# A change to a kernel

A Trainium2 kernel in raw Bass. Each change is traced through the code before it is run; then its result is given, and at the end why.

## The inputs

From the reference program:

~~~python
D_MODEL = 1024
BATCH = 1
SEQ = 256
DEPTH = 2
N_MIXERS = 2
N_CONV = (DEPTH + 1) // 2
N_ATTN = DEPTH // 2
CONV_WIDTH = 31
N_HEADS = 8
HEAD_DIM = D_MODEL // (2 * N_HEADS)
V_DIM = 2 * HEAD_DIM
Q_BLOCK = 128
NUM_BUCKETS = 32
MAX_EXACT = NUM_BUCKETS // 2
MAX_DISTANCE = 128
D_FF = int(math.ceil(8 * D_MODEL / 3 / 256) * 256)
PLE_DIM = 256
EPS = 1e-6
DEPTH_2 = 1
CHUNK = 64
SGU_BLOCK = 128
D_A = 1024
A_GROUPS = 8
A_GROUP_DIM = D_A // A_GROUPS
D_B = 1024
POOL_WINDOWS = (2, 4, 8, 16)
B_GROUPS = len(POOL_WINDOWS)
B_GROUP_DIM = D_B // B_GROUPS
D_C = 1024
CONV_WIDTH_2 = 3
N_BRANCH = 3
SPLIT_SIZES = (D_A, D_A, D_A, D_B, D_B, D_C, D_C, D_C, D_C, N_BRANCH * D_MODEL)
N_IN = sum(SPLIT_SIZES)
SPLIT_OFFSETS = tuple(int(o) for o in np.cumsum(SPLIT_SIZES)[:-1])
RMS_EPS = 1e-6
LN_EPS = 1e-5
_drawn_inputs = setup_inputs
def setup_inputs(seed=0):
    out = dict(first_inputs(seed))
    for name, value in second_inputs(seed + 1).items():
        if name != "x":
            out[name + "_2"] = value
    return out
def setup_inputs(seed=0):
    import zlib
    import numpy as np
    out = dict(_drawn_inputs(seed))
    spreads = {}
    factors = {'conv_b_pw1': 3.064,
     'conv_ln_b': 3.394,
     'attn_q_norm_g': 2.681,
     'attn_k_norm_g': 2.743,
     'attn_lambda_k2': 4.135,
     'ple_norm_g': 5.14,
     'sgu_ln_g_2': 8.0,
     'sgu_ln_b_2': 48.807,
     'sgu_b_2': 8.0,
     'pool_b_2': 8.0,
     'pool_scale_2': 3.62,
     'conv_b_2': 50.073,
     'attn_lambda_k1': 2.856}
    for name, (base, spread) in spreads.items():
        noise = np.random.default_rng([zlib.crc32(name.encode()), seed]).standard_normal(out[name].shape)
        drawn = base * np.exp(spread * noise) if base else spread * noise
        out[name] = __import__('jax').numpy.asarray(drawn.astype(out[name].dtype))
    for name, factor in factors.items():
        out[name] = (out[name] * factor).astype(out[name].dtype)
    return out
~~~

## The kernel

This version passes the check below. Parts that the changes do not touch are left out, as marked.

~~~python
import math
from contextlib import ExitStack
import numpy as np
import concourse.bass as bass
from concourse import mybir
F32 = mybir.dt.float32
F32R = mybir.dt.float32r
I32 = mybir.dt.int32
ALU = mybir.AluOpType
ACT = mybir.ActivationFunctionType
AX = mybir.AxisListType.X
P = 128
SEQ, D = 256, 1024
TT = SEQ // P
KB = D // P
# ... lines 16 to 18 left out
HEADS = 8
HD = 64
NBUCKET = 32
EPS = 1e-6
LN_EPS_2 = 1e-5
LAMBDA_INIT = 0.8 - 0.6 * math.exp(-0.3)
NEG = -1e30
WINDOWS = (2, 4, 8, 16)
HALF = 2048
RAW, SPLIT = 4, 3
GU = DFF // 256
# ... lines 30 to 36 left out
G, NPIECE = {}, 0
for _name, _n in STREAM:
    G[_name] = NPIECE
# ... lines 40 to 58 left out
def build(nc, ws, x_tok, p_feat, par, rows, lam_rows, rel, onehot, sgu_w, pool_m, toep, u_scr, out):
    ctx = ExitStack()
    with ctx:
        def sb(name, shape, dt=F32):
            return ctx.enter_context(nc.sbuf_tensor(name, shape, dt))
        def sem(name):
            return ctx.enter_context(nc.semaphore(name))
        raw = sb("raw", [P, RAW, HALF])
        w_hi = sb("w_hi", [P, SPLIT, HALF], F32R)
        w_lo = sb("w_lo", [P, SPLIT, HALF], F32R)
        h = sb("h", [P, TT, D])
        x_hi = sb("x_hi", [P, KB, SEQ], F32R)
        x_lo = sb("x_lo", [P, KB, SEQ], F32R)
# ... lines 72 to 74 left out
        ident = sb("ident", [P, P])
        ones = sb("ones", [P, P])
        st = sb("st", [P, 96])
        st2 = sb("st2", [P, 64])
        p_t1 = sb("p_t1", [P, 2, SEQ])
        lam_t = sb("lam_t", [P, 4, HD])
        rel_t = sb("rel_t", [NBUCKET, HEADS])
        onehot_t = sb("onehot_t", [NBUCKET, 384])
        bias_row = sb("bias_row", [HEADS, 384])
        NA = 17664
        arena = sb("arena", [P, NA])
        banks = [ctx.enter_context(nc.psum_tensor(f"bank{b}", [P, 512], F32)) for b in range(8)]
# ... lines 87 to 96 left out
        x_s = view(4336, TT, D)
# ... lines 98 to 108 left out
        p_t0 = view(9456, 2, SEQ)
# ... lines 110 to 162 left out
        hi_done, lo_done, w_used = sem("hi_done"), sem("lo_done"), sem("w_used")
# ... lines 164 to 167 left out
        def S(name):
            if name not in ev:
                ev[name] = sem(name)
            return ev[name]
        def lo_ready(eng, g):
            if g == 0:
                eng.wait_ge(S("first_lo_b"), 1)
            elif g in POOL_LO:
                eng.wait_ge(S("lo_pool"), POOL_LO.index(g) + 1)
            else:
                eng.wait_ge(lo_done, g - len([p for p in POOL_LO if p < g]))
        def staged(key):
            return stage_x[:, job_no[key], :] if key[0] == "x" else stage[:, job_no[key] % 2, :]
        def col(name, i=0, n=1):
            return prm[:, PCOL[name] + i:PCOL[name] + i + n]
        filled = {}
        jobs = {}
        job_no = {}
        block = ctx.enter_context(nc.Block())
        @block.sync
        def _(sp):
# ... lines 189 to 191 left out
            sp.dma_start(raw[:, 0, 0:D], ws[0][:, 0:D]).then_inc(S("raw_first"), 16)
            sp.dma_start(raw[:, 0, D:HALF], ws[0][:, D:HALF]).then_inc(raw_loaded[0], 16)
            for g in range(1, NPIECE):
# ... lines 195 to 198 left out
                sp.dma_start(raw[:, g % RAW, :], ws[g]).then_inc(raw_loaded[g % RAW], 16)
# ... lines 200 to 209 left out
        def _(pe):
            released = [None] * 8
            frees = [0] * 8
            count = {"filled": 0, "gain": 0}
            def begin(b):
                if released[b]:
                    pe.wait_ge(*released[b])
            def end(key, b, ins, piece=None, release=None):
                if release is None:
                    frees[b] += 1
                    release = (bank_free[b], frees[b])
                if piece is None:
                    ins.then_inc(pe_filled, 1)
                    count["filled"] += 1
                    filled[key] = (pe_filled, count["filled"], b, release)
                else:
                    ins.then_inc(w_used, 1)
                    filled[key] = (w_used, piece + 1, b, release)
                released[b] = release
            def mm3(dst, s_hi, s_lo, m_hi, m_lo, first, last):
                pe.matmul(dst, s_hi, m_hi, start=first, stop=False)
                pe.matmul(dst, s_hi, m_lo, start=False, stop=False)
                return pe.matmul(dst, s_lo, m_hi, start=False, stop=last)
            def tok(ap, k, t):
                return ap[:, k, t * P:(t + 1) * P]
            def wait_job(*keys):
                for key in keys:
                    pe.wait_ge(*jobs[key])
# ... lines 238 to 259 left out
            def transpose_job(key, src, wait, gain, direct=False):
                pe.wait_ge(*wait)
                n = job_no[key] = len(job_no)
                b = 2 + n % 2
                begin(b)
                for k in range(4):
                    ins = pe.transpose(banks[b][:, k * P:(k + 1) * P], src[:, k * P:(k + 1) * P], ident[:, :])
                if gain:
                    count["gain"] += 1
                    jobs[key] = (S("x_split"), count["gain"])
                end(("tr",) + key, b, ins, release=jobs[key] if direct else None)
                if not gain:
                    jobs[key] = released[b]
# ... lines 273 to 284 left out
            def projection_part(layer, g, b, t, n):
                begin(b)
                for k in range(2):
                    c = slice(k * D + n * 512, k * D + (n + 1) * 512)
                    ins = mm3(banks[b][:, :], tok(z_hi, KB - 2 + k, t), tok(z_lo, KB - 2 + k, t),
                              w_hi[:, g % SPLIT, c], w_lo[:, g % SPLIT, c], k == 0, k == 1)
                end(("proj", layer, t, n), b, ins, g if t == 1 and n == 1 else None)
            def projection(layer, g, bank, between=None):
                pe.wait_ge(S("p_split"), layer + 1)
                lo_ready(pe, g)
                for t in range(TT):
                    for n in range(2):
# ... lines 297 to 302 stand in the diff
                for c in range(2):
                    for k in range(KB):
                        if ready and c == 0 and k % 4 == 0:
                            ready(k // 4)
                        w = slice(k * 256 + c * P, k * 256 + (c + 1) * P)
                        ins = mm3(banks[b][:, c * SEQ:(c + 1) * SEQ], w_hi[:, g % SPLIT, w], w_lo[:, g % SPLIT, w],
                                  x_hi[:, k, :], x_lo[:, k, :], k == 0, k == KB - 1)
                end(key, b, ins, g, release)
# ... lines 311 to 314 left out
            def ffn(layer, m):
                g0 = G[f"ffn{layer}"]
                def hidden_job(i):
                    n = job_no[("hid", layer, i)] = len(job_no)
                    b = 2 + n % 2
                    begin(b)
# ... lines 321 to 353 left out
                for i in range(GU):
                    token_chunk(("gu", layer, i), g0 + gu_at(i), x_hi, x_lo, ready=ready_from(m) if i == 0 else None,
                                release=lambda t: (S("hidden"), 2 * (GU * layer + i) + t + 1),
# ... lines 357 to 361 left out
            def ple(layer, m):
                g0 = G[f"ple{layer}"]
                token_chunk(("ple", layer, 0), g0, x_hi, x_lo, ready=ready_from(m), hooks=later(m, 1))
                token_chunk(("ple", layer, 1), g0 + 2, x_hi, x_lo, between=lambda: h_jobs(m + 1, 0))
            def keep_warm(times, b):
                begin(b)
                for _ in range(times):
                    pe.transpose(banks[b][:, 0:P], ident[:, :], ident[:, :])
            def keep_busy(times, b):
                begin(b)
# ... lines 372 to 403 stand in the diff
                i, b = f - CONV_PE, (5, 2, 3, 5)[f - CONV_PE]
                pe.wait_ge(S("taps_built"), i + 1)
                pe.wait_ge(S(f"ld_u{i % 3}"), 64 * (i // 3 + 1))
                begin(b)
                for q in range(ROUNDS):
                    for j in range(QUADS):
                        ins = pe.matmul(banks[b][j * LANE:(j + 1) * LANE, 0:SEQ], taps_of[:, i, q, j, :],
                                        u_rows[i % 3][:, j, 4 * q:4 * q + SEQ], start=q == 0, stop=q == ROUNDS - 1)
                end(("conv", f), b, ins, release=(S("conv_pe"), i + 1))
            def mean_of(f, last=False):
# ... lines 414 to 417 left out
                ins = pe.matmul(banks[0][:, 0:SEQ], inv_d, y[:, f, :], start=False, stop=last)
                if last:
                    end("mean", 0, ins, release=(S("centred"), 4))
            for f in (0, 4, 1, 5, 2, 6):
                pw1(f)
# ... lines 423 to 450 left out
            for t, b in enumerate((3, 2)):
                end(("var", t), b, pe.matmul(banks[b][:, 0:1], y_sums[:, t * P:(t + 1) * P], one_32nd, start=True, stop=True),
                    release=(S("y_var"), t + 1))
# ... lines 454 to 642 left out
            for n in range(2):
                token_chunk(("wout", n), G["wout"] + 2 * n, x_hi, x_lo, ready=job_ready("merged") if n == 0 else None,
                            hooks={(0, 0): [y_jobs("merged", merged, 1)]} if n == 0 else {},
                            release=h_release(6, n))
        def take(eng, key):
            s, v, b, _ = filled[key]
            eng.wait_ge(s, v)
            return banks[b], bank_free[b]
        def freed(eng, key):
            eng.wait_ge(*filled[key][3])
        @block.gpsimd
        def _(pool):
            n = [0]
            def link(ins):
                n[0] += 1
                ins.then_inc(pool_step, 1)
                pool.wait_ge(pool_step, n[0])
            link(pool.memset(ident[:, :], 0.0))
            pool.affine_select(out=ident[:, :], in_=ident[:, :], compare_op=ALU.not_equal, fill=1.0, base=0,
                               pattern=[[-1, P]], channel_multiplier=1).then_inc(S("consts"), 1)
            pool.memset(ones[:, :], 1.0).then_inc(S("consts"), 1)
            pool.memset(inv_d, 1.0 / D).then_inc(S("consts"), 1)
            pool.memset(u_pad[:, :, TAPS - 1 + SEQ:PADDED], 0.0)
            pool.memset(u_pad[:, :, 0:TAPS - 1], 0.0).then_inc(S("consts"), 1)
# ... lines 667 to 675 stand in the diff
                                   lanes.unsqueeze(1).to_broadcast([P, ROUNDS * QUADS, LANE]),
                                   prm[:, at:at + ROUNDS * QUADS].unsqueeze(2).to_broadcast([P, ROUNDS * QUADS, LANE]),
                                   ALU.mult).then_inc(S("taps_built"), 1)
            def low(g):
                pool.wait_ge(hi_done, g + 1)
                pool.tensor_tensor(w_lo[:, g % SPLIT, :], raw[:, g % RAW, :], w_hi[:, g % SPLIT, :].bitcast(F32),
# ... lines 682 to 694 stand in the diff
            low(4)
            build_taps(0)
            low(5)
            build_taps(1)
            pool.wait_ge(S("p_hi"), 1)
            pool.tensor_tensor(z_lo[:, KB - 2:KB, :], p_t0, z_hi[:, KB - 2:KB, :].bitcast(F32), ALU.subtract) \
# ... lines 701 to 707 left out
            pool.wait_ge(S("conv"), 2)
            link(pool.tensor_tensor(y_part, y[:, 0, :], y[:, 1, :], ALU.add))
            pool.wait_ge(S("conv_pe"), 1)
            link(pool.tensor_tensor(y_part, y_part, y[:, 4, :], ALU.add))
            low(9)
            pool.wait_ge(S("conv"), 3)
            pool.tensor_tensor(y_part, y_part, y[:, 2, :], ALU.add).then_inc(S("y_part"), 1)
            low(10)
            pool.wait_ge(S("ld_b2"), 16)
            pool.wait_ge(S("x_scaled_1"), 1)
            pool.wait_ge(S("x_scaled"), 1)
            for n_ in range(2):
                for t in range(TT):
                    c = slice(n_ * 512, (n_ + 1) * 512)
                    pool.tensor_tensor(h[:, t, c], h[:, t, c], row_b2[:, c], ALU.add).then_inc(S("h_biased"), 1)
            pool.wait_ge(S("bias_row"), 2)
            pool.wait_ge(S("ld_u0"), 128)
            pool.dma_start(toep, bias_row[:, :].unsqueeze(1).to_broadcast([HEADS, P, 384])).then_inc(S("toep_out"), 16)
            pool.memset(one_32nd, 1.0 / LANE).then_inc(S("one_32nd"), 1)
            pool.wait_ge(S("y_var"), 2)
            pool.tensor_tensor(st[:, 84:86], st[:, 82:84], st2[:, 56:58], ALU.pow).then_inc(S("y_r"), 1)
            pool.wait_ge(S("h_done"), 4)
            pool.wait_ge(S("toep_out"), 16)
            pool.dma_start(toep_t[:, :, 0:SEQ], bass.AP(toep.tensor, P - 1, [[383, P], [P * 384, HEADS], [1, SEQ]])) \
                .then_inc(S("ld_toep"), 16)
            pool.dma_start(toep_t[:, :, SEQ:384], bass.AP(toep.tensor, 2 * P - 1, [[383, P], [P * 384, HEADS], [1, P]])) \
                .then_inc(S("ld_toep"), 16)
            def h_factor(m):
                pool.wait_ge(S("h_ss"), 4 * m + 4)
                c = 4 * (m % 2)
                link(pool.tensor_tensor(st[:, 8:10], st[:, c:c + 2], st[:, c + 2:c + 4], ALU.add))
                link(pool.tensor_scalar(st2[:, 58:60], st[:, 8:10], 1.0 / D, EPS, ALU.mult, ALU.add))
                pool.tensor_tensor(st2[:, 2 * m:2 * m + 2], st2[:, 58:60], st2[:, 56:58], ALU.pow).then_inc(S("r_done"), 1)
# ... lines 741 to 744 left out
            for n_ in range(4):
# ... lines 746 to 748 left out
                pool.tensor_tensor(st2[:, c], qk_v, st2[:, 56:57].to_broadcast([P, 16]), ALU.pow).then_inc(S("qk_r"), 1)
            for n_ in range(2):
# ... lines 751 to 753 left out
                pool.tensor_tensor(st2[:, c], st2[:, c], st2[:, 56:57].to_broadcast([P, 8]), ALU.pow).then_inc(S("o_r"), 1)
# ... lines 755 to 764 left out
            pool.memset(sgu_t[HD:P, :, 0:HD], 0.0).then_inc(S("sgu_masked"), 1)
# ... lines 766 to 776 left out
            for t in range(TT):
                pool.wait_ge(S("h_ss"), 27 + t)
                link(pool.tensor_tensor(st[:, 8 + t:9 + t], st2[:, 58 + t:59 + t], st[:, 2 + t:3 + t], ALU.add))
                pool.tensor_tensor(st2[:, 12 + t:13 + t], st[:, 8 + t:9 + t], st2[:, 56:57], ALU.pow).then_inc(S("out_r"), 1)
        @block.scalar
        def _(act):
            fed = [0]
            def feed(to):
                while fed[0] <= min(to, NPIECE - 1):
                    g = fed[0]
                    act.wait_ge(raw_loaded[g % RAW], 16 * (g // RAW + 1))
                    if g >= SPLIT:
                        act.wait_ge(w_used, g - SPLIT + 1)
                    act.activation(w_hi[:, g % SPLIT, :], raw[:, g % RAW, :], ACT.Copy).then_inc(hi_done, 1)
                    fed[0] += 1
# ... lines 792 to 798 left out
            def split_hi(key, dst, k0, w):
                freed(act, ("tr",) + key)
                src = staged(key).rearrange("p (k c) -> p k c", k=4)
                act.activation(dst[:, k0:k0 + 4, w], src, ACT.Copy).then_inc(S("t_hi"), 1)
            def h_split(m, n):
                for t in range(TT):
                    split_hi((m, n, t), x_hi, 4 * n, slice(t * P, (t + 1) * P))
            def scaled_hi(m, n, t, gname):
                bank, _ = take(act, ("tr", m, n, t))
                for k in range(4):
                    ins = act.activation(x_hi[:, 4 * n + k, t * P:(t + 1) * P], bank[:, k * P:(k + 1) * P], ACT.Copy,
                                         scale=col(gname, 4 * n + k))
                ins.then_inc(S("t_hi"), 1)
# ... lines 812 to 821 left out
            def plain_hi(key, dst, k0, w):
                bank, _ = take(act, ("tr",) + key)
                src = bank[:, :].rearrange("p (k c) -> p k c", k=4)
                act.activation(dst[:, k0:k0 + 4, w], src, ACT.Copy).then_inc(S("t_hi"), 1)
            def ffn(layer, m, gname):
                g0 = G[f"ffn{layer}"]
                def hidden_hi(i):
                    bank, _ = take(act, ("tr", "hid", layer, i))
                    k0 = (2 * i) % KB
                    act.activation(z_hi[:, k0:k0 + 2, :], bank[:, :].rearrange("p (k s) -> p k s", k=2),
                                   ACT.Copy).then_inc(S("t_hi"), 1)
                for i in range(GU):
# ... lines 834 to 840 left out
                    for t in range(TT):
# ... lines 842 to 844 left out
                        act.activation(silu_t[:, t, :], bank[:, 0:256], ACT.Silu,
                                       scale=st2[:, 2 * m + t:2 * m + t + 1]).then_inc(S("silu"), 1)
# ... lines 847 to 862 left out
            def ple(layer, m):
                g0 = G[f"ple{layer}"]
                for n in range(2):
# ... lines 866 to 870 left out
                    for t in range(TT):
# ... lines 872 to 876 left out
                        act.activation(gate_t[:, t, :], bank[:, :], ACT.Sigmoid,
                                       scale=st2[:, 2 * m + t:2 * m + t + 1]).then_inc(free, 1)
                h_stats(m + 1, 1)
                split_hi((m + 1, 1, 0), x_hi, 4, slice(0, P))
                feed(g0 + 6)
                split_hi((m + 1, 1, 1), x_hi, 4, slice(P, 2 * P))
            def p_split(layer):
                act.wait_ge(S(f"ld_p{layer}"), 16)
                act.activation(z_hi[:, KB - 2:KB, :], p_t1[:, :, :] if layer else p_t0, ACT.Copy).then_inc(S("p_hi"), 1)
            def proj_copy(layer):
                for t in range(TT):
                    for n in range(2):
                        bank, free = take(act, ("proj", layer, t, n))
                        act.activation(pp[:, t, n * 512:(n + 1) * 512], bank[:, :], ACT.Copy).then_inc(free, 1)
            act.wait_ge(S("consts"), 1)
            table(ACT.Sigmoid)
            for t in range(TT):
                act.wait_ge(S(f"ld_h{t}"), 16)
# ... lines 895 to 912 stand in the diff
                if q >= 2:
                    act.wait_ge(S("u"), q - 1)
                src = bank[:, SEQ:2 * SEQ] if q else banks[5][:, 0:SEQ]
                act.activation(sig[:, q % 2, :], src, ACT.Sigmoid, bias=col("b_g", f)).then_inc(S("sig"), 1)
            def conv_out(f):
                bank, _ = take(act, ("conv", f))
                act.activation(y[:, f, :], bank[:, 0:SEQ], ACT.Identity, bias=col("dw_b", f)).then_inc(S("conv_pe"), 1)
# ... lines 920 to 923 left out
            def spread(f):
                i = f - CONV_PE
                act.wait_ge(S("u_out"), 16 * (i + 1))
                if i >= 3:
                    take(act, ("conv", f - 3))
                for t0 in range(4):
                    act.dma_start(u_rows[i % 3][t0 * LANE:(t0 + 1) * LANE, :, :],
# ... lines 931 to 936 stand in the diff
            feed(4)
            spread(4)
            p_split(0)
            sigmoid(1)
            feed(5)
            sigmoid(5)
# ... lines 943 to 965 left out
            for t, n_ in ((0, 0), (0, 1)):
                bank, free = take(act, ("proj", 0, t, n_))
                act.activation(pp[:, t, n_ * 512:(n_ + 1) * 512], bank[:, :], ACT.Copy).then_inc(free, 1)
            for i, (f0, f1) in enumerate(BLOCKS):
# ... lines 970 to 976 left out
                act.activation(z_hi[:, f0:f1, :], v_f[:, f0:f1, :], ACT.Copy).then_inc(S("v_hi"), 1)
            feed(G["pw2"] + 2)
            for t, n_ in ((1, 0), (1, 1)):
                bank, free = take(act, ("proj", 0, t, n_))
                act.activation(pp[:, t, n_ * 512:(n_ + 1) * 512], bank[:, :], ACT.Copy).then_inc(free, 1)
# ... lines 982 to 991 left out
            act.activation(st[:, 90:92], st[:, 88:90], ACT.Exp).then_inc(S("lam_exp"), 1)
# ... lines 993 to 996 left out
            def qk_evac(hg, i, between=None):
                for t in range(TT):
# ... lines 999 to 1003 left out
                    act.activation(qk_t[:, i, t, :], bank[:, :], ACT.Copy, scale=st2[:, 4 + t:5 + t]).then_inc(free, 1)
# ... lines 1005 to 1009 left out
            def qk_features(hg, i):
                for t in range(TT):
# ... lines 1012 to 1014 left out
                    act.activation((q_f, k_f)[i][:, :, t * P:(t + 1) * P],
                                   bank[:, :].rearrange("p (j s) -> p j s", j=4), ACT.Copy,
                                   scale=st[:, 92 + i:93 + i]).then_inc(free, 1)
            def exps(hd):
                act.wait_ge(S("lg_read"), 2 * hd + 2)
                v, c0 = lg[hd % 2], 4 * (hd % 2)
                for lo, w, c in ((0, SEQ, 2), (SEQ, SEQ, 3), (2 * SEQ, P, 0), (2 * SEQ + P, P, 1)):
                    ins = act.activation(v[:, lo:lo + w], v[:, lo:lo + w], ACT.Exp, scale=-1.0,
                                         bias=st[:, 64 + c0 + c:65 + c0 + c], accum_out=st[:, 72 + c0 + c:73 + c0 + c])
                ins.then_inc(S("exps"), 1)
            def weights(hd):
                bank, free = take(act, ("tr", "w", hd))
                act.activation(w_f[hd], bank[:, 0:384], ACT.Copy).then_inc(S("w_copied"), 1)
# ... lines 1028 to 1040 left out
            def o_hi(n):
                for t in range(TT):
                    bank, _ = take(act, ("tr", "o", n, t))
                    act.activation(z_hi[:, 4 * n:4 * n + 4, t * P:(t + 1) * P], bank[:, :].rearrange("p (k c) -> p k c", k=4),
                                   ACT.Copy, scale=st[:, 95:96]).then_inc(S("t_hi"), 1)
# ... lines 1046 to 1114 left out
            for t in range(TT):
                act.activation(junk_v[:, t, :], av[:, t, :], ACT.Square, bias=st[:, 20 + t:21 + t],
                               accum_out=st[:, 22 + t:23 + t]).then_inc(S("v_var"), 1)
            evac("au", ACT.Gelu_apprx_tanh, au)
            evac("az", ACT.Silu, az)
            for n in range(2):
# ... lines 1121 to 1125 left out
                for t in range(TT):
                    bank, free = take(act, (("ga", n), t))
                    act.activation(gate[:, t, n * 512:(n + 1) * 512], bank[:, :], ACT.Sigmoid,
                                   scale=st2[:, 10 + t:11 + t]).then_inc(free, 1)
# ... lines 1130 to 1133 left out
            for n in range(2):
                if n:
                    for w in range(4):
                        bank, _ = take(act, ("pool", w))
                        act.activation(z_hi[:, 2 * w:2 * w + 2, :], bank[:, :].rearrange("p (k s) -> p k s", k=2),
                                       ACT.Copy).then_inc(S("t_hi"), 1)
                ahead(G["bz"] + 2 * n + 1)
                for t in range(TT):
# ... lines 1142 to 1144 left out
                    act.activation(az[:, t, n * 512:(n + 1) * 512], bank[:, :], ACT.Silu,
                                   scale=st2[:, 10 + t:11 + t]).then_inc(free, 1)
            ahead(G["poolw"])
            for n in range(2):
# ... lines 1149 to 1153 left out
                for t in range(TT):
                    bank, free = take(act, (("gb", n), t))
                    freed(act, (("wa", n), t))
                    act.activation(gate[:, t, n * 512:(n + 1) * 512], bank[:, :], ACT.Sigmoid,
                                   scale=st2[:, 10 + t:11 + t]).then_inc(free, 1)
# ... lines 1159 to 1162 left out
            for j in range(KB):
# ... lines 1164 to 1169 left out
                act.activation(c_h[:, s, :], bank[:, 0:SEQ], ACT.Copy).then_inc(S("c_hc"), 1)
# ... lines 1171 to 1174 left out
                act.activation(z_hi[:, j, :], c_f[:, s, :], ACT.Copy).then_inc(S("yc_hi"), 1)
            for n in range(2):
                ahead(G["gc"] + 2 * n + 1)
                for t in range(TT):
                    bank, free = take(act, (("gc", n), t))
                    freed(act, (("wb", n), t))
                    act.activation(gate[:, t, n * 512:(n + 1) * 512], bank[:, :], ACT.Sigmoid,
                                   scale=st2[:, 10 + t:11 + t]).then_inc(free, 1)
# ... lines 1183 to 1190 left out
            def out_half(t, n_):
# ... lines 1192 to 1194 left out
                act.activation(av[:, t, c], av[:, t, c], ACT.Copy, scale=st2[:, 12 + t:13 + t]).then_inc(S(f"out_ready_{t}"), 1)
# ... lines 1196 to 1203 left out
        def _(dve):
            fed = [0]
            n = [0]
            def link(ins):
                n[0] += 1
                ins.then_inc(dve_step, 1)
                dve.wait_ge(dve_step, n[0])
            def feed(to):
                while fed[0] <= min(to, NPIECE - 1):
                    g = fed[0]
                    fed[0] += 1
                    if g in POOL_LO:
                        continue
                    dve.wait_ge(hi_done, g + 1)
                    dve.tensor_tensor(w_lo[:, g % SPLIT, :], raw[:, g % RAW, :], w_hi[:, g % SPLIT, :].bitcast(F32),
                                      ALU.subtract).then_inc(lo_done, 1)
# ... lines 1220 to 1250 left out
            def gain_block(key, gain):
                bank, free = take(dve, ("tr",) + key)
                s = job_no[key] % 2
                if stage_read[s] and key[0] != "x":
                    dve.wait_ge(S("x_split"), stage_read[s])
                dve.tensor_tensor(staged(key).rearrange("p (k c) -> p k c", k=4),
                                  bank[:, :].rearrange("p (k c) -> p k c", k=4),
                                  gain.unsqueeze(2).to_broadcast([P, 4, P]), ALU.mult).then_inc(free, 1)
            def split_lo(key, hi, lo, k0, w):
                s = job_no[key] % 2
                hi_count[0] += 1
                split_count[0] += 1
                stage_read[s] = split_count[0]
                dve.wait_ge(S("t_hi"), hi_count[0])
                dve.tensor_tensor(lo[:, k0:k0 + 4, w], staged(key).rearrange("p (k c) -> p k c", k=4),
                                  hi[:, k0:k0 + 4, w].bitcast(F32), ALU.subtract).then_inc(S("x_split"), 1)
            def scaled_lo(m, n, t, gname):
                bank, free = take(dve, ("tr", m, n, t))
                hi_count[0] += 1
                split_count[0] += 1
                dve.wait_ge(S("t_hi"), hi_count[0])
                for k in range(4):
                    w = slice(t * P, (t + 1) * P)
                    ins = dve.scalar_tensor_tensor(out=x_lo[:, 4 * n + k, w], in0=bank[:, k * P:(k + 1) * P],
                                                   scalar=col(gname, 4 * n + k), in1=x_hi[:, 4 * n + k, w].bitcast(F32),
                                                   op0=ALU.mult, op1=ALU.subtract)
                ins.then_inc(S("x_split"), 1)
            def h_split(m, n, gname):
                for t in range(TT):
                    gain_block((m, n, t), col(gname, 4 * n, 4))
                    if n and m in BY_TILE:
                        split_lo((m, n, t), x_hi, x_lo, 4 * n, slice(t * P, (t + 1) * P))
                for t in range(0 if n and m in BY_TILE else TT):
                    split_lo((m, n, t), x_hi, x_lo, 4 * n, slice(t * P, (t + 1) * P))
            def plain_lo(key, hi, lo, k0, w):
                bank, free = take(dve, ("tr",) + key)
                hi_count[0] += 1
                dve.wait_ge(S("t_hi"), hi_count[0])
                dve.tensor_tensor(lo[:, k0:k0 + 4, w], bank[:, :].rearrange("p (k c) -> p k c", k=4),
                                  hi[:, k0:k0 + 4, w].bitcast(F32), ALU.subtract).then_inc(free, 1)
            def ffn(layer, m, gname):
                g0 = G[f"ffn{layer}"]
                def hidden_lo(i):
# ... lines 1294 to 1296 left out
                    dve.wait_ge(S("t_hi"), hi_count[0])
                    dve.tensor_tensor(z_lo[:, k0:k0 + 2, :], bank[:, :].rearrange("p (k s) -> p k s", k=2),
                                      z_hi[:, k0:k0 + 2, :].bitcast(F32), ALU.subtract).then_inc(free, 1)
# ... lines 1300 to 1328 left out
            def add_h(key, n, t):
                bank, free = take(dve, key)
                hs = h[:, t, n * 512:(n + 1) * 512]
                dve.tensor_tensor(hs, hs, bank[:, :], ALU.add).then_inc(S("h_done"), 1)
            def ple(layer, m, gname):
                g0 = G[f"ple{layer}"]
                for n in range(2):
                    ahead(g0 + 2 * n)
                    if n:
                        h_split(m + 1, 0, gname)
                    ahead(g0 + 2 * n + 1)
                    for t in range(TT):
                        freed(dve, (("ple", layer, n), t))
                        c = slice(n * 512, (n + 1) * 512)
                        dve.tensor_tensor(prod_t[:, t, :], gate_t[:, t, :], pp[:, t, c], ALU.mult).then_inc(S("gate_used"), 1)
                        dve.wait_ge(S("gate_used"), 4 * layer + 2 * n + t + 1)
                        dve.tensor_tensor(h[:, t, c], h[:, t, c], prod_t[:, t, :], ALU.add).then_inc(S("h_done"), 1)
                h_split(m + 1, 1, gname)
                feed(g0 + 6)
            def p_split(layer):
                dve.wait_ge(S("p_hi"), layer + 1)
                dve.tensor_tensor(z_lo[:, KB - 2:KB, :], p_t1[:, :, :] if layer else p_t0, z_hi[:, KB - 2:KB, :].bitcast(F32),
# ... lines 1351 to 1369 stand in the diff
                q = PW_AT[f]
                bank, free = take(dve, ("pw1", f))
                dve.wait_ge(S("sig"), q + 1)
                if f == CONV_PE + 3:
                    dve.wait_ge(S("u_out"), 16)
                dve.scalar_tensor_tensor(out=u_pad[:, slot[f], TAPS - 1:TAPS - 1 + SEQ], in0=bank[:, 0:SEQ], scalar=col("b_a", f),
                                         in1=sig[:, q % 2, :], op0=ALU.add, op1=ALU.mult).then_inc(S("u"), 1)
            def taps_on_vector(f, side):
                last = [0, 0]
                dve.wait_ge(S("u"), PW_AT[f] + 1)
                if f:
                    dve.wait_ge(S("conv"), f)
                sums = (banks[6][:, 0:SEQ], banks[6][:, SEQ:2 * SEQ])
                for tap in range(TAPS):
                    if tap in side:
                        side[tap]()
                    c, shifted, w = tap % 2, u_pad[:, slot[f], tap:tap + SEQ], col("dw_w", f * TAPS + tap)
                    if tap == 0:
                        ins = dve.tensor_scalar(sums[0], shifted, w, col("dw_b", f), ALU.mult, ALU.add)
                    elif tap == 1:
                        ins = dve.tensor_scalar(sums[1], shifted, w, None, ALU.mult)
                    else:
                        dve.wait_ge(dve_step, last[c])
                        ins = dve.scalar_tensor_tensor(out=y_odd[:, f % 2, :] if tap == TAPS - 2 else sums[c], in0=shifted, scalar=w, in1=sums[c],
                                                       op0=ALU.mult, op1=ALU.add)
                    n[0] += 1
                    ins.then_inc(dve_step, 1)
# ... lines 1397 to 1409 stand in the diff
            bank, free = take(dve, "mean")
            dve.wait_ge(S("conv_pe"), KB - CONV_PE)
            dve.wait_ge(S("conv"), CONV_PE)
            for i in range(4):
                k = slice(2 * i, 2 * i + 2)
                dve.tensor_tensor(y[:, k, :], y[:, k, :], bank[:, 0:SEQ].unsqueeze(1).to_broadcast([P, 2, SEQ]),
                                  ALU.subtract).then_inc(S("centred"), 1)
# ... lines 1417 to 1419 left out
            for t in range(TT):
                bank, free = take(dve, ("var", t))
                dve.tensor_scalar(st[:, 82 + t:83 + t], bank[:, 0:1], 1.0, EPS, ALU.mult, ALU.add).then_inc(S("y_var"), 1)
            dve.wait_ge(S("y_r"), 1)
            for t in range(TT):
                dve.tensor_scalar(y_diag[:, t, :], ident[:, :], st[:, 84 + t:85 + t], None, ALU.mult).then_inc(S("y_diag"), 1)
# ... lines 1426 to 1458 left out
            dve.wait_ge(S("ld_lam"), 16)
            link(dve.tensor_tensor(lam_t[:, 0:4:2, :], lam_t[:, 0:4:2, :], lam_t[:, 1:4:2, :], ALU.mult))
            dve.tensor_reduce(st[:, 88:90], lam_t[:, 0:4:2, :], AX, ALU.add).then_inc(S("lam_sum"), 1)
            dve.tensor_scalar(st[:, 92:93], col("q_g"), HD ** -0.5, None, ALU.mult).then_inc(S("attn_small"), 1)
            dve.tensor_scalar(st[:, 93:94], col("k_g"), 1.0, None, ALU.mult).then_inc(S("attn_small"), 1)
            dve.tensor_scalar(st[:, 95:96], col("sub_g"), 1.0 - LAMBDA_INIT, None, ALU.mult).then_inc(S("attn_small"), 1)
# ... lines 1465 to 1494 left out
            def mix(hd):
# ... lines 1496 to 1504 left out
                dve.scalar_tensor_tensor(out=wt[:, p, SEQ:384], in0=v[:, 2 * SEQ + P:768],
                                         scalar=st2[:, 52 + 2 * p:53 + 2 * p], in1=v[:, 2 * SEQ:2 * SEQ + P],
                                         op0=ALU.mult, op1=ALU.add).then_inc(S("w_mix"), 1)
# ... lines 1508 to 1519 left out
            def o_split(n_):
                for t in range(TT):
                    bank, free = take(dve, ("tr", "o", n_, t))
                    hi_count[0] += 1
                    dve.wait_ge(S("t_hi"), hi_count[0])
                    k, c = slice(4 * n_, 4 * n_ + 4), slice(t * P, (t + 1) * P)
                    dve.scalar_tensor_tensor(out=z_lo[:, k, c], in0=bank[:, :].rearrange("p (k c) -> p k c", k=4),
                                             scalar=st[:, 95:96], in1=z_hi[:, k, c].bitcast(F32), op0=ALU.mult,
                                             op1=ALU.subtract).then_inc(free, 1)
# ... lines 1529 to 1589 left out
            dve.tensor_scalar(st[:, 20:22], st[:, 20:22], -1.0 / D, None, ALU.mult).then_inc(S("v_mean"), 1)
# ... lines 1591 to 1596 left out
            for t in range(TT):
# ... lines 1598 to 1600 left out
                dve.tensor_tensor(av[:, t, :], av[:, t, :], ln_row[:, 1, :], ALU.add).then_inc(S("sgu_ready"), 1)
                if t:
                    ahead(G["au"] + 1)
            for t in range(TT):
                dve.tensor_scalar(diag[:, t, :], ident[:, :], st2[:, 10 + t:11 + t], None, ALU.mult).then_inc(S("diag"), 1)
# ... lines 1606 to 1641 left out
            for w in range(4):
                bank, free = take(dve, ("pool", w))
                hi_count[0] += 1
                dve.wait_ge(S("t_hi"), hi_count[0])
                dve.tensor_tensor(z_lo[:, 2 * w:2 * w + 2, :], bank[:, :].rearrange("p (k s) -> p k s", k=2),
                                  z_hi[:, 2 * w:2 * w + 2, :].bitcast(F32), ALU.subtract).then_inc(free, 1)
# ... lines 1648 to 1650 left out
            for n_ in range(2):
                c = slice(n_ * 512, (n_ + 1) * 512)
                for t in range(TT):
                    bank, free = take(dve, ("pooled", n_, t))
                    dve.tensor_tensor(au[:, t, c], bank[:, :], pool_row[:, 0, c], ALU.add).then_inc(free, 1)
# ... lines 1656 to 1750 left out
def kernel(**inputs):
# ... lines 1752 to 1763 left out
    pw1 = a["conv_w_pw1"][0]
# ... lines 1765 to 1842 left out
~~~

## The check

Each version is built for the chip and then run in the instruction-level simulator with its race detector on. The run must end, and the outputs must be finite and agree with the reference within bounds. A version can fail by a data race, a semaphore race, a deadlock, NaN or inf, wrong values, a read of memory that it has not written, or a refusal by the build. The simulator fills memory that was never written with NaN and refuses most reads of bytes that still belong to an earlier tile.

## Change 1, to the kernel above

~~~diff
--- before.py
+++ after.py
@@ -297,6 +297,18 @@
                         projection_part(layer, g, bank[2 * t + n], t, n)
                     if t == 0 and between:
                         between()
+            def feature_passes(key, g, b, release):
+                pe.wait_ge(hi_done, g + 1)
+                begin(b)
+                for c in range(2):
+                    for j, (w_part, x_part) in enumerate(((w_hi, x_hi), (w_hi, x_lo), (w_lo, x_hi))):
+                        if c == 0 and j == 2:
+                            lo_ready(pe, g)
+                        for k in range(KB):
+                            w = slice(k * 256 + c * P, k * 256 + (c + 1) * P)
+                            ins = pe.matmul(banks[b][:, c * SEQ:(c + 1) * SEQ], w_part[:, g % SPLIT, w], x_part[:, k, :],
+                                            start=j == 0 and k == 0, stop=j == 2 and k == KB - 1)
+                end(key, b, ins, g, release)
             def feature_piece(key, g, b, release=None, ready=None):
                 lo_ready(pe, g)
                 begin(b)
@@ -372,32 +384,55 @@
                 for _ in range(times):
                     pe.matmul(banks[b][:, 0:P], ones[:, :], ident[:, :], start=True, stop=True)
             pe.wait_ge(S("consts"), 4)
-            keep_busy(19, 7)
+            keep_busy(15, 7)
+            def x_job(n, t):
+                key, b = ("x", n, t), (2, 3, 1, 6)[2 * n + t]
+                if t == 0:
+                    pe.wait_ge(S("x_scaled_0"), 1)
+                else:
+                    pe.wait_ge(S("x_scaled_1"), n + 1)
+                job_no[key] = len(job_no)
+                for k in range(4):
+                    ins = pe.transpose(banks[b][:, k * P:(k + 1) * P], x_s[:, t, n * 512 + k * P:n * 512 + (k + 1) * P],
+                                       ident[:, :])
+                count["gain"] += 1
+                jobs[key] = (S("x_split"), count["gain"])
+                end(("tr",) + key, b, ins, release=jobs[key])
             for n in range(2):
                 for t in range(TT):
-                    transpose_job(("x", n, t), x_s[:, t, n * 512:(n + 1) * 512], (S(("x_scaled", "x_scaled_1")[t]), 1), True)
+                    x_job(n, t)
             pe.wait_ge(S("ld_bias"), 32)
             begin(4)
             end("bias", 4, pe.matmul(banks[4][0:HEADS, 0:384], rel_t[:, :], onehot_t[:, :], start=True, stop=True))
-            keep_busy(5, 7)
+            keep_busy(2, 7)
             def first_piece():
                 b = (0, 5)
                 for n in range(2):
-                    wait_job(("x", n, 0), ("x", n, 1))
-                    pe.wait_ge(S(("first_lo_a", "first_lo_b")[n]), 1)
-                    for c in range(2):
-                        if n == 0:
+                    if n == 0:
+                        pe.wait_ge(S("first_hi"), 1)
+                        for c in range(2):
                             begin(b[c])
-                        for k in range(4 * n, 4 * n + 4):
-                            w = slice(k * 256 + c * P, k * 256 + (c + 1) * P)
-                            ins = mm3(banks[b[c]][:, 0:SEQ], w_hi[:, 0, w], w_lo[:, 0, w], x_hi[:, k, :], x_lo[:, k, :],
-                                      k == 0, k == KB - 1)
+                    else:
+                        pe.wait_ge(hi_done, 1)
+                    pe.wait_ge(S("t_hi"), 2 * n + 2)
+                    for j, (w_part, x_part) in enumerate(((w_hi, x_hi), (w_hi, x_lo), (w_lo, x_hi))):
+                        if j == 1:
+                            wait_job(("x", n, 0), ("x", n, 1))
+                        if j == 2:
+                            pe.wait_ge(S(("first_lo_a", "first_lo_b")[n]), 1)
+                        for c in range(2):
+                            for k in range(4 * n, 4 * n + 4):
+                                w = slice(k * 256 + c * P, k * 256 + (c + 1) * P)
+                                ins = pe.matmul(banks[b[c]][:, 0:SEQ], w_part[:, 0, w], x_part[:, k, :],
+                                                start=j == 0 and k == 0, stop=j == 2 and k == KB - 1)
                 end(("pw1", 0), 0, ins, 0, (S("u"), 1))
                 released[5] = (S("u"), 1)
             def pw1(f):
                 q = PW_AT[f]
                 if q == 0:
                     first_piece()
+                elif q <= 2:
+                    feature_passes(("pw1", f), G["pw1"] + q, (0, 1, 4, 7)[q % 4], (S("u"), q + 1))
                 else:
                     feature_piece(("pw1", f), G["pw1"] + q, (0, 1, 4, 7)[q % 4], (S("u"), q + 1))
             def conv_taps(f):
@@ -667,9 +702,12 @@
             link(pool.memset(st2[:, 56:58], -0.5))
             pool.dma_start(rel_t[:, :], rel).then_inc(S("ld_bias"), 16)
             pool.dma_start(onehot_t[:, :], onehot).then_inc(S("ld_bias"), 16)
-            pool.wait_ge(S("x_ss"), 2)
-            link(pool.tensor_scalar(st2[:, 60:62], st[:, 80:82], 1.0 / D, EPS, ALU.mult, ALU.add))
-            pool.tensor_tensor(st2[:, 48:50], st2[:, 60:62], st2[:, 56:58], ALU.pow).then_inc(S("x_r"), 1)
+            for t in range(TT):
+                pool.wait_ge(S("x_ss"), t + 1)
+                link(pool.tensor_scalar(st2[:, 60 + t:61 + t], st[:, 80 + t:81 + t], 1.0 / D, EPS, ALU.mult, ALU.add))
+                pool.tensor_tensor(st2[:, 48 + t:49 + t], st2[:, 60 + t:61 + t], st2[:, 56 + t:57 + t], ALU.pow) \
+                    .then_inc(S("x_r"), 1)
+            pool.dma_start(lam_t[:, :, :], bass.AP(lam_rows.tensor, 0, [[0, P], [HD, 4], [1, HD]])).then_inc(S("ld_lam"), 16)
             def build_taps(i):
                 at = PCOL["dw_q"] + ROUNDS * QUADS * i
                 pool.tensor_tensor(taps_of[:, i, :, :, :].rearrange("p q j c -> p (q j) c"),
@@ -682,13 +720,6 @@
                                    ALU.subtract).then_inc(S("lo_pool"), 1)
             pool.wait_ge(S("ld_par"), 16)
             pool.wait_ge(S("lanes"), 1)
-            pool.wait_ge(S("first_hi"), 1)
-            pool.tensor_tensor(w_lo[:, 0, 0:D], raw[:, 0, 0:D], w_hi[:, 0, 0:D].bitcast(F32), ALU.subtract) \
-                .then_inc(S("first_lo_a"), 1)
-            pool.wait_ge(hi_done, 1)
-            pool.tensor_tensor(w_lo[:, 0, D:HALF], raw[:, 0, D:HALF], w_hi[:, 0, D:HALF].bitcast(F32), ALU.subtract) \
-                .then_inc(S("first_lo_b"), 1)
-            pool.dma_start(lam_t[:, :, :], bass.AP(lam_rows.tensor, 0, [[0, P], [HD, 4], [1, HD]])).then_inc(S("ld_lam"), 16)
             pool.wait_ge(lo_done, 1)
             low(2)
             low(3)
@@ -895,18 +926,16 @@
                 act.activation(sq_x[:, t, :], h[:, t, :], ACT.Square, accum_out=st[:, 80 + t:81 + t]) \
                    .then_inc(S("x_ss"), 1)
             act.wait_ge(S("ld_par"), 16)
-            act.wait_ge(S("x_r"), 1)
-            act.activation(x_s[:, 0, :], h[:, 0, :], ACT.Copy, scale=st2[:, 48:49]).then_inc(S("x_scaled"), 1)
+            for t in range(TT):
+                scaled_hi("x", 0, t, "conv_g")
             act.wait_ge(S("raw_first"), 16)
             act.activation(w_hi[:, 0, 0:D], raw[:, 0, 0:D], ACT.Copy).then_inc(S("first_hi"), 1)
-            h_split("x", 0)
+            for t in range(TT):
+                scaled_hi("x", 1, t, "conv_g")
             act.wait_ge(raw_loaded[0], 16)
             act.activation(w_hi[:, 0, D:HALF], raw[:, 0, D:HALF], ACT.Copy).then_inc(hi_done, 1)
             fed[0] = 1
-            h_split("x", 1)
-            feed(2)
-            act.dma_start(p_t0, p_feat[0]).then_inc(S("ld_p0"), 16)
-            act.dma_start(p_t1[:, :, :], p_feat[1]).then_inc(S("ld_p1"), 16)
+            feed(1)
             def sigmoid(f):
                 q = PW_AT[f]
                 bank, _ = take(act, ("pw1", f))
@@ -931,6 +960,9 @@
                                   bass.AP(u_scr.tensor, i * P * PADDED + t0, [[PADDED, LANE], [LANE * PADDED, QUADS], [1, SPREAD]])) \
                        .then_inc(S(f"ld_u{i % 3}"), 16)
             sigmoid(0)
+            feed(2)
+            act.dma_start(p_t0, p_feat[0]).then_inc(S("ld_p0"), 16)
+            act.dma_start(p_t1[:, :, :], p_feat[1]).then_inc(S("ld_p1"), 16)
             feed(3)
             sigmoid(4)
             store(4)
@@ -1351,19 +1383,24 @@
                                   ALU.subtract).then_inc(S("p_split"), 1)
             dve.wait_ge(S("consts"), 1)
             dve.tensor_reduce(lanes, ident[:, :].rearrange("p (s c) -> p c s", s=QUADS), AX, ALU.add).then_inc(S("lanes"), 1)
+            dve.wait_ge(S("x_r"), 1)
+            dve.tensor_scalar(x_s[:, 0, :], h[:, 0, :], st2[:, 48:49], None, ALU.mult).then_inc(S("x_scaled_0"), 1)
+            dve.wait_ge(S("x_r"), 2)
+            for n_ in range(2):
+                c = slice(n_ * 512, (n_ + 1) * 512)
+                dve.tensor_scalar(x_s[:, 1, c], h[:, 1, c], st2[:, 49:50], None, ALU.mult).then_inc(S("x_scaled_1"), 1)
             dve.wait_ge(S("ld_par"), 16)
-            dve.wait_ge(S("x_ss"), 2)
-            dve.wait_ge(S("x_r"), 1)
-            dve.tensor_scalar(x_s[:, 1, :], h[:, 1, :], st2[:, 49:50], None, ALU.mult).then_inc(S("x_scaled_1"), 1)
-            for t in range(TT):
-                gain_block(("x", 0, t), col("conv_g", 0, 4))
+            for t in range(TT):
+                scaled_lo("x", 0, t, "conv_g")
+            dve.wait_ge(S("first_hi"), 1)
+            dve.tensor_tensor(w_lo[:, 0, 0:D], raw[:, 0, 0:D], w_hi[:, 0, 0:D].bitcast(F32), ALU.subtract) \
+                .then_inc(S("first_lo_a"), 1)
+            for t in range(TT):
+                scaled_lo("x", 1, t, "conv_g")
+            dve.wait_ge(hi_done, 1)
+            dve.tensor_tensor(w_lo[:, 0, D:HALF], raw[:, 0, D:HALF], w_hi[:, 0, D:HALF].bitcast(F32), ALU.subtract) \
+                .then_inc(S("first_lo_b"), 1)
             fed[0] = 1
-            for t in range(TT):
-                split_lo(("x", 0, t), x_hi, x_lo, 0, slice(t * P, (t + 1) * P))
-            for t in range(TT):
-                gain_block(("x", 1, t), col("conv_g", 4, 4))
-            for t in range(TT):
-                split_lo(("x", 1, t), x_hi, x_lo, 4, slice(t * P, (t + 1) * P))
             feed(2)
             dve.wait_ge(S("consts"), 4)
             def gated(f):
@@ -1397,13 +1434,14 @@
                     last[c] = n[0]
                 dve.wait_ge(dve_step, n[0])
                 dve.tensor_tensor(y[:, f, :], sums[0], y_odd[:, f % 2, :], ALU.add).then_inc(S("conv"), 1)
-            bank, free = take(dve, "bias")
-            dve.tensor_copy(bias_row[:, 0:SEQ], bank[0:HEADS, 0:SEQ]).then_inc(free, 1)
-            freed(dve, "bias")
-            dve.tensor_scalar(bias_row[:, 0:1], bias_row[:, 0:1], 1.0, None, ALU.mult).then_inc(S("bias_row"), 1)
-            dve.memset(bias_row[:, SEQ:384], NEG).then_inc(S("bias_row"), 1)
+            def bias_out():
+                bank, free = take(dve, "bias")
+                dve.tensor_copy(bias_row[:, 0:SEQ], bank[0:HEADS, 0:SEQ]).then_inc(free, 1)
+                freed(dve, "bias")
+                dve.tensor_scalar(bias_row[:, 0:1], bias_row[:, 0:1], 1.0, None, ALU.mult).then_inc(S("bias_row"), 1)
+                dve.memset(bias_row[:, SEQ:384], NEG).then_inc(S("bias_row"), 1)
             gated(0)
-            taps_on_vector(0, {13: lambda: gated(4), 27: lambda: gated(1)})
+            taps_on_vector(0, {3: bias_out, 13: lambda: gated(4), 27: lambda: gated(1)})
             taps_on_vector(1, {6: lambda: gated(5), 20: lambda: gated(2)})
             taps_on_vector(2, {2: lambda: gated(6), 25: lambda: gated(3)})
             taps_on_vector(3, {4: lambda: gated(7)})
~~~

### Trace

1. The hunks in order.
   - PE gains `feature_passes`: `w_hi`/`w_lo` slot `g % SPLIT`, `x_hi`/`x_lo`, bank `b`, waits `hi_done` and `lo_ready`.
   - PE head: `keep_busy` counts change. `x_job` transposes `x_s` into banks 2, 3, 1, 6, waiting on `x_scaled_0` and `x_scaled_1`. `first_piece` becomes three passes over banks 0 and 5. `pw1` takes `feature_passes` for q = 1 and 2.
   - GpSimd: the `x_r` work is split per t, and the `lam_t` DMA moves earlier.
   - GpSimd loses the two piece-0 `w_lo` subtractions and their waits.
   - ACT: the scaling of `x_s[:, 0, :]`, which incremented `x_scaled`, is removed. `scaled_hi` replaces `h_split`, and `feed(2)` with the two p DMAs moves after `sigmoid(0)`.
   - DVE: both `x_s` scalings, `scaled_lo`, and the piece-0 `w_lo` subtractions.
   - DVE: `bias_out` moves inside the taps of f = 0, at tap 3.

2. `feature_passes`, first use q = 1, so g = 1. `pe.wait_ge(hi_done, 2)` covers `w_hi` slot 1. At c = 0, j = 2, `lo_ready` covers `w_lo`, and c = 1 follows on the same queue. All of `x_hi` and `x_lo` was awaited in `first_piece`, earlier on PE. Does interleaving the two column halves of one bank break accumulation? All 24 matmuls of c = 0 end before c = 1 starts. The c = 1 start clears the bank's bits but not its data, as the Trainium skill's PSUM page says, and c = 0 needs no further add. This closes.

3. `x_job` has no `begin(b)`. Banks 2, 3, 1 and 6 get their first printed use here; `keep_busy` writes bank 7 and the bias matmul bank 4. Bank 1 is next taken by `pw1` at q = 1, where `begin(1)` waits for `x_split` at the third job's count, 3. Bank 6 is next written by DVE as `sums`, on the engine that reads it in `scaled_lo`, and only after `dve.wait_ge(S("u"), 1)`, which the whole first piece precedes. Both reuses are ordered.

4. Bank sharing between readers: `scaled_hi` (ACT) reads a bank and increments `t_hi` on its fourth copy. `scaled_lo` (DVE) first waits `t_hi` at `hi_count`, 1 through 4 in the order x00, x01, x10, x11, the same order on ACT. The two engines never read one bank together. `split_count` reaches 4 and PE's `gain` count is 4, so the numbers agree.

5. `first_piece`: for n = 0, `first_hi` at 1 and `t_hi` at 2 precede `w_hi` times `x_hi` for k 0 to 3. The `wait_job` calls precede `x_lo`, and `first_lo_a` precedes `w_lo`. For n = 1, the waits are `hi_done` 1, `t_hi` 4, `x_split` 4 and `first_lo_b`. Start is raised at j = 0, k = 0 only, once each in banks 0 and 5. This closes.

6. GpSimd `x_r`: for t = 0 it waits `x_ss` 1, writes `st2[:, 60]`, links, and writes column 48. For t = 1 it uses columns 61 and 49. DVE waits `x_r` 1 then 2. The constant `st2[:, 56:58]` is written by a linked memset before. The operands are plain SBUF scalars. This closes.

7. Could ACT's moved `feed(2)` starve the front? `feed(1)` handles g = 1. Then `sigmoid(0)` waits for `pw1` 0, which needs only piece 0 from ACT and DVE. DVE's `feed(2)` handles g = 1 and, if g = 2 is in `POOL_LO` as `low(2)` implies, skips it. `low(2)` waits `hi_done` 3, which arrives after `sigmoid(0)`. There is no cycle here.

8. `bias_out` at tap 3 frees bank 4, which `pw1` at q = 2 (f = 1) needs through `begin(4)`. DVE reaches tap 3 after `gated(0)`, which needs q = 0 only, and `gated(1)` comes at tap 27. There is no circular wait.

9. Does every wait on a semaphore whose increment moved still have a producer? The removed ACT line was `act.activation(x_s[:, 0, :], ...).then_inc(S("x_scaled"), 1)`. Its successor on DVE increments `S("x_scaled_0")`, a different name. PE's wait was renamed with it. The GpSimd stream still holds, outside every hunk, after `low(10)`:
   `pool.wait_ge(S("x_scaled_1"), 1)`
   `pool.wait_ge(S("x_scaled"), 1)`.
   `S(name)` creates a fresh semaphore for an unseen name, so the build raises nothing. No printed line increments `x_scaled` any more, and the only printed increment before the change was the deleted one. The value stays 0.

10. Following that stop: GpSimd executes its queue in order, so it never reaches the `h_biased` adds, `toep`, the `one_32nd` memset, or the `y_r` pow. DVE holds `dve.wait_ge(S("y_r"), 1)` before `y_diag`, so DVE stops as well, and the run cannot end. This holds on every schedule, since the wait is unconditional.

11. The neighbouring wait `x_scaled_1` at 1 now covers only the first of two half-row scalings of `h[:, 1, :]`. The pool adds would later write both halves. Is that a race? Before it, the pool waits `conv` 3, incremented by DVE far behind the scalings, and PE's job for the second half awaited `x_scaled_1` 2 ahead of the chain that feeds `conv`. The order holds, and the adds are not reached in any case.

12. Weighing: the front of the kernel traces clean on banks, counts and operands, so no race or stale read is expected ahead of the stop. The fault met first is the orphaned GpSimd wait on `x_scaled`, certain on every schedule. The forecast is a hang. The remaining doubt is an unseen line that increments `x_scaled`.

Verdict before the run: it deadlocks (chance of passing: 4 in 100).

### Result

The version deadlocked.

~~~text
DeadlockException: Deadlock detected!
simulate(): machine quiescent with 25 timeline(s) still parked — deadlock:
  core 0 I-1036: parked on SemWait { wait: SyncWait { sync_type: semaphore, id: 147, ant_name: Some("one_32nd"), wait_mode: sem_ge_imm, wait_value: Some(1), wait_reg: None }, receive_overhead_ns: 12 }
  core 0 I-6392: parked on SemWait { wait: SyncWait { sync_type: semaphore, id: 175, ant_name: Some("x_scaled"), wait_mode: sem_ge_imm, wait_value: Some(1), wait_reg: None }, receive_overhead_ns: 35 }
  core 0 I-6639: parked on SemWait { wait: SyncWait { sync_type: semaphore, id: 150, ant_name: Some("scaled"), wait_mode: sem_ge_imm, wait_value: Some(1), wait_reg: None }, receive_overhead_ns: 8 }
[cut]
~~~

## Trying a fix

Step 9 found this fault: I-6392 is parked on `x_scaled` at 1, whose increment was deleted, and I-1036 on `one_32nd` follows from step 10. The repair waits for `x_scaled_0` at 1 and, since step 11's scaling now has two halves, `x_scaled_1` at 2.

~~~diff
--- before.py
+++ after.py
@@ -746,6 +746,6 @@
             low(10)
             pool.wait_ge(S("ld_b2"), 16)
-            pool.wait_ge(S("x_scaled_1"), 1)
-            pool.wait_ge(S("x_scaled"), 1)
+            pool.wait_ge(S("x_scaled_1"), 2)
+            pool.wait_ge(S("x_scaled_0"), 1)
             for n_ in range(2):
                 for t in range(TT):
~~~

DVE increments `x_scaled_0` once and `x_scaled_1` twice near its head, before anything that needs the Pool adds, so both waits are reachable and cover every scaling read of `h`. No semaphore is added. The remaining risk is a second fault that the stop hid, likely in the left-out arena views or in the order of the moved `p_t0` load. The printed front traces clean, so a pass is favoured. Chance of passing: 85 in 100.

The patched version passed the check.

The pass shows that, with these two waits changed, the check meets no further fault; the patched version was not run on a chip. The patch cures the hang and gives up no part of the change. `x_scaled_0` supplies the missing producer. `x_scaled_1` at 2 makes the order on the second half direct, where step 11 already finds it through `conv`; no run tested that line alone. No printed line waits on the old name any more.

## Why change 1 failed

The deciding rule is that a wait needs a producer for its full count, and it comes from the code: `S(name)` makes a semaphore for any name, so the build accepts an orphan. Before the change, the deleted ACT increment protected the GpSimd wait. A chip would hang too (not run): the Trainium skill's page on debugging hangs lists unsatisfiable semaphore waits as a cause.

The trace in hindsight. Step 9 decided the case, and its finding holds.

Step 10 is loose about where DVE stops: `one_32nd` is parked as well, and DVE calls `take(dve, ("var", t))` before `y_r`, so it likely stops there already. The wait on `one_32nd`, likely on PE, is not printed.

Steps 7 and 8 lean on `POOL_LO` and `PW_AT`, which are not printed; the pass shows no cycle there.

Step 12's doubt about an unseen increment of `x_scaled` is settled: none arrived. Step 11 closed the race on `h[:, 1, :]` through the `conv` chain. The patched version waits for 2 directly, so its pass does not test that chain alone.

To carry over. When a change moves an instruction to another engine and renames its semaphore, search every engine's stream, outside the hunks too, for waits on the old name and count the increments left; a helper that creates semaphores on demand will not report an orphan.
